# A change to a kernel

A Trainium2 kernel in Tile. Each change is traced through the code before it is run; then its result is given, and at the end why.

## The inputs

From the reference program:

~~~python
D_MODEL = 1024
BATCH = 1
SEQ = 512
DEPTH = 2
CTX_LEN = 256
GRID_W = 64
N_HEADS = 8
QK_NOPE = 64
QK_ROPE = 32
V_DIM = 64
Q_LORA = 256
KV_LORA = 256
ROPE_THETA = 10000.0
Q_BLOCK = 128
ATTN_SCALE = 1.0 / math.sqrt(QK_NOPE + QK_ROPE)
CONV_WIDTH = 512
CONV_K = 3
S5_WIDTH = 512
S5_GROUP = 16
S5_GROUPS = S5_WIDTH // S5_GROUP
S5_STATE = 64
DT_MIN = 1e-3
DT_MAX = 1e-1
N_BRANCH = 3
D_FF = 4 * D_MODEL
EPS = 1e-6
OFF_Q = 0
OFF_KV = OFF_Q + Q_LORA
OFF_PE = OFF_KV + KV_LORA
OFF_CB = OFF_PE + QK_ROPE
OFF_CC = OFF_CB + CONV_WIDTH
OFF_CX = OFF_CC + CONV_WIDTH
OFF_S5 = OFF_CX + CONV_WIDTH
OFF_G = OFF_S5 + S5_WIDTH
IN_COLS = OFF_G + N_BRANCH * D_MODEL
kernel_name = 'hybrid_mla_shortconv_s5_dit_block'
~~~

The reference program's inputs, by name, type and shape:

~~~text
x: float32 [1, 512, 1024]
c: float32 [1, 1024]
ctx: float32 [1, 256, 1024]
c_ctx: float32 [1024]
ada_w: float32 [2, 1024, 6144]
ada_b: float32 [2, 6144]
norm_mix: float32 [2, 1024]
w_in: float32 [2, 1024, 5664]
mla_q_norm: float32 [2, 256]
mla_w_uq: float32 [2, 256, 768]
mla_kv_norm: float32 [2, 256]
mla_w_ukv: float32 [2, 256, 1024]
mla_w_o: float32 [2, 512, 1024]
conv_w: float32 [2, 3, 512]
conv_w_out: float32 [2, 512, 1024]
s5_a_re: float32 [2, 2, 32, 64]
s5_a_im: float32 [2, 2, 32, 64]
s5_log_dt: float32 [2, 2, 32]
s5_b_re: float32 [2, 2, 32, 64, 16]
s5_b_im: float32 [2, 2, 32, 64, 16]
s5_c_re: float32 [2, 2, 32, 16, 64]
s5_c_im: float32 [2, 2, 32, 16, 64]
s5_d: float32 [2, 512]
s5_w_glu: float32 [2, 512, 2048]
w_out: float32 [2, 1024, 1024]
norm_mlp: float32 [2, 1024]
mlp_w1: float32 [2, 1024, 4096]
mlp_w2: float32 [2, 4096, 1024]
norm_final: float32 [1024]
~~~

## The kernel

This version passes the check below. Parts that the changes do not touch are left out, as marked.

~~~python
import math
from contextlib import ExitStack
import numpy as np
import concourse.bass as bass
import concourse.tile as tile
from concourse import mybir
from concourse._compat import with_exitstack
F32 = mybir.dt.float32
F32R = mybir.dt.float32r
I32 = mybir.dt.int32
AF = mybir.ActivationFunctionType
OP = mybir.AluOpType
AX = mybir.AxisListType
PSUM = bass.MemoryType.PSUM
DRAM = bass.MemoryType.DRAM
D = 1024
KD = D // 128
NL = 512
NCX = 256
NTOK = NL + NCX
HEADS = 8
G = 32
CH = 16
T = 8
NCHUNK = NTOK // T
NCC = NCX // T
DFF = 4096
EPS = 1e-6
O_Q, O_KV, O_PE, O_CB, O_CC, O_CX, O_S5, O_G = 0, 256, 512, 544, 1056, 1568, 2080, 2592
SCALE = 1.0 / math.sqrt(96.0)
MAGIC = 12582912.0
V_MIX, V_MLP, V_CONV, V_Q, V_KV, V_C = 0, 16, 32, 56, 60, 64
NVEC = 80
NSLAB = 39
NWR, NWH = 5, 4
# ... lines 36 to 48 stand in the diff
                  s5_log_dt, s5_b_re, s5_b_im, s5_c_re, s5_c_im, s5_d, s5_w_glu, w_out, norm_mlp, mlp_w1,
                  mlp_w2, norm_final, rope, out, dbg=None):
    nc = tc.nc
    mark = dbg or (lambda *a: None)
    cst = ctx.enter_context(tc.tile_pool(name="cst", bufs=1))
    big = ctx.enter_context(tc.tile_pool(name="big", bufs=1))
    wpool = ctx.enter_context(tc.tile_pool(name="wts", bufs=2))
    slabs = ctx.enter_context(tc.tile_pool(name="slabs", bufs=NSLAB))
    sm = ctx.enter_context(tc.tile_pool(name="sm", bufs=2))
    psum = ctx.enter_context(tc.tile_pool(name="psum", bufs=2, space=PSUM))
    dram = ctx.enter_context(tc.tile_pool(name="dram", bufs=1, space=DRAM))
    def slab(name, dt=F32):
        return slabs.tile([128, NTOK], dt, name=name, tag="slab")
    def psA(name="psA"):
        return psum.tile([128, 1024], F32, name=name, tag="psA", bufs=2)
    def psB(name="psB"):
        return psum.tile([128, 512], F32, name=name, tag="psB", bufs=4)
    def psN(n):
        return psA() if n > 512 else psB()
    def f32(ap):
        return ap.bitcast(F32)
    ident = cst.tile([128, 128], F32, name="ident")
    nc.gpsimd.memset(ident, 0.0)
    nc.gpsimd.affine_select(ident[:], ident[:], compare_op=OP.not_equal, fill=1.0, base=0,
# ... lines 73 to 76 left out
    for o, src, n in ((V_MIX, norm_mix, 16), (V_MLP, norm_mlp, 16), (V_CONV, conv_w, 24), (V_Q, mla_q_norm, 4),
                      (V_KV, mla_kv_norm, 4), (V_C, c, 8), (V_C + 8, c_ctx, 8)):
        s = src if len(src.shape) == 1 else src.rearrange(
            {2: "a b -> (a b)", 3: "a b c -> (a b c)"}[len(src.shape)])
        nc.sync.dma_start(rows[o:o + n, 0:128], s.rearrange("(n p) -> n p", p=128))
    nc.sync.dma_start(rows[0:96, 128:256], ada_b.rearrange("l (n p) -> (l n) p", p=128))
    ptv = psB()
    nc.tensor.transpose(ptv[:, 0:NVEC], rows[0:NVEC, 0:128], ident[0:NVEC, 0:NVEC])
    nc.tensor.transpose(ptv[:, 128:224], rows[0:96, 128:256], ident[0:96, 0:96])
# ... lines 86 to 89 left out
    cz = cst.tile([128, KD, 32], F32, name="cz")
    nc.vector.memset(cz, 0.0)
    sgc = sm.tile([128, 16], F32, name="sgc")
    nc.scalar.activation(sgc, vec[:, V_C:V_C + 16], AF.Sigmoid)
    nc.vector.tensor_mul(cz[:, :, 0:2].rearrange("p k s -> p s k"),
                         vec[:, V_C:V_C + 16].rearrange("p (s k) -> p s k", s=2),
                         sgc.rearrange("p (s k) -> p s k", s=2))
    asp = [dram.tile([4, 128, NTOK], F32, name=f"asp{l}") for l in range(2)]
    xsp = dram.tile([KD, 128, NTOK], F32, name="xsp")
    vsp = [dram.tile([4, 128, NTOK], F32, name=f"vsp{l}") for l in range(2)]
    zsc = [dram.tile([G, 128, NCHUNK], F32, name=f"zsc{l}") for l in range(2)]
    ysc = [dram.tile([G, 128, NCHUNK], F32, name=f"ysc{l}") for l in range(2)]
# ... lines 102 to 109 stand in the diff
        return wpool.tile([128, 1024], F32R, name="wl", tag="wl", bufs=NWH)
    class Weights:
        def __init__(self, n, loads):
            self.n, self.loads = n, loads
        def load(self):
            self.raw = wraw()
            self.loads(self.raw)
        def split(self):
            self.hi, self.lo = whi(), wlo()
            nc.scalar.activation(self.hi[:, :self.n], self.raw[:, :self.n], AF.Copy)
            look.get("lo", nc.vector).tensor_sub(self.lo[:, :self.n], self.raw[:, :self.n], f32(self.hi[:, :self.n]))
        def cols(self, o, stride, nk):
            return [[w[:, o + k * stride:o + k * stride + 128] for k in range(nk)] for w in (self.hi, self.lo)]
    def block(src):
        nk, ncol = src.shape[0] // 128, src.shape[1]
        return Weights(nk * ncol, lambda raw: nc.sync.dma_start(
            raw[:, :nk * ncol].rearrange("p (k c) -> p k c", k=nk), src.rearrange("(k p) c -> p k c", p=128)))
    steps = []
    look = {"load": 4, "split": 2, "cap": 4}
    def step(fn, w=None, hold=False):
        steps.append((fn, w, hold))
    def emit():
        ws = [w for _, w, _ in steps if w is not None]
        done = {"load": 0, "split": 0, "live": 0}
        c = -1
        def ahead():
            while done["load"] < min(len(ws), c + 1 + look["load"]):
                ws[done["load"]].load()
                done["load"] += 1
            while done["split"] < len(ws) and (done["split"] <= c or (
                    done["split"] <= c + look["split"] and done["live"] < look["cap"])):
                if done["split"] == done["load"]:
                    break
                ws[done["split"]].split()
                done["split"] += 1
# ... lines 145 to 157 left out
    class Background:
# ... lines 159 to 162 left out
        def step(self, n=1):
            while n > 0 and self.q:
                try:
                    next(self.q[0])
# ... lines 167 to 172 left out
    def staged(items, *stages):
        st = [dict() for _ in items]
        for t in range(len(items) + len(stages) - 1):
            for s in reversed(range(len(stages))):
                if 0 <= t - s < len(items):
                    stages[s](items[t - s], st[t - s])
            yield
    def segs(nt):
        return ((0, NL),) if nt == NL else ((0, NL), (NL, NTOK))
    def mm_hi(ps, w, ah, sg, o=0):
# ... lines 183 to 187 left out
    def mm_lo(ps, w, al, sg, o=0):
# ... lines 189 to 191 left out
                nc.tensor.matmul(ps[:, s - o:e - o], w[0][k], al[k][:, s:e], start=False, stop=(k == n - 1))
    def mm3(ps, w, ah, al, sg, o=0):
        mm_hi(ps, w, ah, sg, o)
        mm_lo(ps, w, al, sg, o)
    def split(src, hi, lo):
        nc.scalar.activation(hi, src, AF.Copy)
        nc.vector.tensor_sub(lo, src, f32(hi))
    modT = [cst.tile([128, 48, 2], F32, name=f"mod{l}") for l in range(2)]
# ... lines 200 to 216 stand in the diff
    def ada_out(i, st):
        l, n, _ = i
        pt = psB()
        for b in range(2):
            nc.tensor.transpose(pt[:, b * 128:(b + 1) * 128], st["ev"][:, b * 128:(b + 1) * 128], ident)
        dst = modT[l][:, 2 * n:2 * n + 2, :]
        nc.vector.reduce_sum(dst, pt[:, 0:256].rearrange("p (b j r) -> p b r j", b=2, j=4)[:, :, 0:2, :], axis=AX.X)
        nc.vector.tensor_add(dst, dst, adab[:, l, 2 * n:2 * n + 2, None].to_broadcast([128, 2, 2]))
        if n // 4 in (1, 4):
            w, k = n // 16, 2 * (n % 4)
# ... lines 227 to 234 stand in the diff
        nc.vector.tensor_scalar(v, ss, scale, EPS, op0=OP.mult, op1=OP.add)
        nc.vector.tensor_scalar(y.bitcast(I32), v.bitcast(I32), -0.5, 1597463007.0, op0=OP.mult, op1=OP.add)
        for _ in range(3):
            nc.vector.tensor_mul(t, y, y)
            nc.vector.scalar_tensor_tensor(t, t, -0.5, v, op0=OP.mult, op1=OP.mult)
            nc.vector.scalar_tensor_tensor(y, t, 1.5, y, op0=OP.add, op1=OP.mult)
        return y
    def col_stats(acc, s, e, scale):
        ps = psB()
# ... lines 244 to 247 left out
        return rsqrt_(ps[:, 0:2 * n].rearrange("p (j t) -> p j t", t=2)[:, :, 0], n, scale)
    def bcast(r, n):
        ps = psN(n * 128)
        for j in range(n):
            nc.tensor.transpose(ps[:, j * 128:(j + 1) * 128], r[:, j:j + 1].to_broadcast([128, 128]), ident)
        return ps
    def modulate(l, w, X, rb, segments, xh, xl, ks=range(KD), lag=MLAG):
        sh = modT[l][:, 24 * w:24 * w + 8, :]
        ts = {}
        def hi(k):
            t = ts[k] = slab("t")
            for s, e, i in segments:
                nc.vector.scalar_tensor_tensor(t[:, s:e], X[:, k, s:e], amod[l][:, w, k, i:i + 1], rb(s, e),
                                               op0=OP.mult, op1=OP.mult)
                nc.scalar.activation(xh[k][:, s:e], t[:, s:e], AF.Identity, bias=sh[:, k, i:i + 1])
                if k % 2:
                    nc.scalar.activation(t[:, s:e], t[:, s:e], AF.Identity, bias=sh[:, k, i:i + 1])
        def lo(k):
            t = ts.pop(k)
            for s, e, i in segments:
                if k % 2:
                    nc.gpsimd.tensor_sub(xl[k][:, s:e], t[:, s:e], f32(xh[k][:, s:e]))
                else:
                    nc.vector.scalar_tensor_tensor(xl[k][:, s:e], t[:, s:e], sh[:, k, i:i + 1],
                                                   f32(xh[k][:, s:e]), op0=OP.add, op1=OP.subtract)
        ks = list(ks)
        for i in range(len(ks) + lag):
            if i < len(ks):
                hi(ks[i])
            if i >= lag:
                lo(ks[i - lag])
    def sq_acc(acc, src, s, e, first):
        if first:
            nc.scalar.activation(acc[:, s:e], src, AF.Square)
        else:
            q = slab("sq")
            nc.scalar.activation(q[:, s:e], src, AF.Square)
            nc.vector.tensor_add(acc[:, s:e], acc[:, s:e], q[:, s:e])
    arec = [cst.tile([128, 2, 2, G], F32, name=f"arec{l}") for l in range(2)]
# ... lines 287 to 292 stand in the diff
                              src[l].rearrange("d g p -> g d p"))
        nc.sync.dma_start(rw[64:96, 0:16], s5_d[l].rearrange("(g c) -> g c", c=CH))
        pt = psB()
        nc.tensor.transpose(pt[:, 0:64], rw[0:64, 0:128], ident[0:64, 0:64])
        nc.tensor.transpose(pt[0:16, 128:160], rw[64:96, 0:16], ident[64:96, 64:96])
        wk, pw = slab("s5wk"), slab("s5pw")
        nt_ = [0]
        def tl(n=1):
            o = nt_[0]
            nt_[0] += n * G
            assert nt_[0] <= NTOK
            return wk[:, o:o + n * G]
        ar, ai, dT, dt, mag, sn, cs, den, s_, c_, m_, u_ = (tl() for _ in range(12))
        ta, tb = tl(4), tl(4)
        z, n, r, q = (ta[:, i * G:i * G + G] for i in range(4))
        z2, n2, r2, q2 = (tb[:, i * G:i * G + G] for i in range(4))
        P = pw[:, 0:576].rearrange("p (k m g) -> p k m g", k=9, m=2)
        fr, fi, dTk = (pw[:, 576 + G * i:576 + G * i + G] for i in range(3))
        ve.tensor_copy(ar, pt[:, 0:32])
        ve.tensor_copy(ai, pt[:, 32:64])
        ve.tensor_copy(dTk[0:16], pt[0:16, 128:160])
        for dd in range(2):
            nc.sync.dma_start(dt[64 * dd:64 * dd + 64], s5_log_dt[l, dd].partition_broadcast(64))
        def weave(*chains):
            chains = list(chains)
            while chains:
                for c_ in list(chains):
                    if next(c_, c_) is c_:
                        chains.remove(c_)
        def exp_(o, src, z, n, r, q):
            yield ve.tensor_scalar(z, src, -87.0, 88.0, op0=OP.max, op1=OP.min)
# ... lines 324 to 327 left out
            yield ve.tensor_scalar(q, r, 1.0 / 5040, None, op0=OP.mult)
            for f in (720, 120, 24, 6, 2, 1):
                yield ve.scalar_tensor_tensor(q, q, 1.0 / f, r, op0=OP.add, op1=OP.mult)
            yield ve.tensor_scalar(n.bitcast(I32), n, 127.0, 8388608.0, op0=OP.add, op1=OP.mult)
            yield ve.scalar_tensor_tensor(o, q, 1.0, n, op0=OP.add, op1=OP.mult)
        def den_():
            yield ve.tensor_mul(den, ar, ar)
# ... lines 335 to 340 stand in the diff
        def mag_():
            yield ve.tensor_mul(mag, dt, ar)
            yield from exp_(mag, mag, z2, n2, r2, q2)
        def angle():
            yield ve.tensor_mul(z, dt, ai)
            yield ve.tensor_scalar(n, z, 2.0 / math.pi, MAGIC, op0=OP.mult, op1=OP.add)
            yield ve.tensor_scalar(n, n, MAGIC, None, op0=OP.subtract)
# ... lines 348 to 391 left out
        def cmul(*a, **k):
            for _ in cmul_(*a, **k):
                pass
        ve.tensor_mul(P[:, 1, 0], mag, cs)
        ve.tensor_mul(P[:, 1, 1], mag, sn)
        gp.memset(P[:, 0, 0], 1.0)
        gp.memset(P[:, 0, 1], 0.0)
        def powers():
            for i, k in ((1, 1), (2, 2), (4, 4)):
                v = lambda t: t[:, 0:k * G].rearrange("p (k g) -> p k g", k=k)
                a = [P[:, i, m, None, :].to_broadcast([128, k, G]) for m in range(2)]
                yield from cmul_(P[:, i + 1:i + 1 + k, 0], P[:, i + 1:i + 1 + k, 1], *a, P[:, 1:1 + k, 0],
                                 P[:, 1:1 + k, 1], s=(v(ta), v(tb)))
        def factor():
            ni = P[:, 1, 1]
            yield ve.tensor_scalar(m_, P[:, 1, 0], -1.0, None, op0=OP.add)
            yield ve.tensor_mul(mag, ni, ar)
            yield ve.tensor_mul(c_, ni, ai)
            yield ve.tensor_mul(s_, m_, ar)
            yield ve.tensor_mul(u_, m_, ai)
            yield ve.tensor_add(s_, s_, c_)
            yield ve.tensor_sub(mag, mag, u_)
            yield ve.tensor_mul(fr, s_, den)
            yield ve.tensor_mul(fi, mag, den)
        weave(powers(), factor())
        A = arec[l]
        for m in range(2):
            gp.tensor_copy(A[:, 0, m], P[:, 8, 0])
# ... lines 420 to 512 stand in the diff
    SEG1 = ((0, 256), (256, NL))
    E = {}
    def new_xn():
        E["xh"], E["xl"] = [slab("xh", F32R) for _ in range(KD)], [slab("xl", F32R) for _ in range(KD)]
# ... lines 517 to 522 stand in the diff
        xt = wraw()
        src = x[0, j * 128:(j + 1) * 128] if j < 4 else ctx_in[0, (j - 4) * 128:(j - 3) * 128]
        nc.sync.dma_start(xt, src)
        pt = psA()
        for k in range(KD):
            nc.tensor.transpose(pt[:, k * 128:(k + 1) * 128], xt[:, k * 128:(k + 1) * 128], ident)
        if j % 3 == 2:
            nc.vector.tensor_copy(X[:, :, j * 128:(j + 1) * 128], pt.rearrange("p (k t) -> p k t", k=KD))
        else:
# ... lines 532 to 543 stand in the diff
            for p, (wp, ap) in enumerate(((0, 0), (1, 0), (0, 1))):
# ... lines 545 to 566 stand in the diff
    bg.add(prep0)
    def rot_cols(v, o):
        s = v[:, :, o:o + 32].rearrange("p k (a b f) -> p k a b f", a=2, b=2)
        d = v[:, :, o + 32:o + 64].rearrange("p k (a b f) -> p k a b f", a=2, b=2)
        for a in range(2):
            nc.gpsimd.tensor_scalar(d[:, :, a, 0], s[:, :, a, 1], -1.0, None, op0=OP.mult)
            nc.gpsimd.tensor_copy(d[:, :, a, 1], s[:, :, a, 0])
    def roped(d, t):
        nc.gpsimd.tensor_mul(t[64:96, 0:NL], d[96:128, 0:NL], ropt[96:128, :])
        nc.gpsimd.tensor_mul(d[64:96, 0:NL], d[64:96, 0:NL], ropt[64:96, :])
        nc.gpsimd.tensor_add(d[64:96, 0:NL], d[64:96, 0:NL], t[64:96, 0:NL])
    def first_blocks(blocks, SEG, xargs, done):
        l, w, acc = xargs
        ps = {}
        def hi(i):
            def f(wt):
                ps[i] = psA()
                mm_hi(ps[i], wt.cols(0, 128, KD), E["xh"], SEG[:1])
            return f
        def mid():
            E["rc"] = col_stats(E[acc], *SEG[1], 1.0 / D)
# ... lines 588 to 590 left out
        def rest(release):
            s, e = SEG[1]
            rb = bcast(E["rc"], (e - s) // 128)
            modulate(l, w, E["X"], lambda a, b: rb[:, 0:b - a], [(s, e, 1 if s >= NL else 0)], E["xh"], E["xl"])
            for i in range(2):
                mm_lo(ps[i], blocks[i].cols(0, 128, KD), E["xl"], SEG[:1])
            for i in range(2):
                mm3(ps[i], blocks[i].cols(0, 128, KD), E["xh"], E["xl"], SEG[1:])
# ... lines 599 to 601 left out
    def layer(l):
        nt = NTOK if l == 0 else NL
        sg = segs(nt)
        sgA = segs(NTOK)
        SEG = SEG0 if l == 0 else SEG1
        nq = nt // 128
        win = lambda o: block(w_in[l, :, o:o + 128])
# ... lines 609 to 611 left out
        def win_mm(w, sgm):
            ps = psN(sgm[-1][1])
            mm3(ps, w.cols(0, 128, KD), E["xh"], E["xl"], sgm)
# ... lines 615 to 627 left out
        def lat_norm(nm, vcol, ntm):
            rb = bcast(L[nm][3], ntm // 128)
            hs, ls = [], []
            for t in range(2):
# ... lines 632 to 636 left out
                split(z[:, :ntm], h[:, :ntm], lo[:, :ntm])
# ... lines 638 to 643 left out
        def spill_x():
            for k in range(KD):
                nc.sync.dma_start(xsp[k], E["X"][:, k])
            if l == 0:
                bg.step(PR[1])
        if l == 0:
            step(lambda: [lat_in("kv", i, NTOK)(kvp[i]) for i in range(2)])
        else:
            first_blocks([win(O_KV), win(O_KV + 128)], SEG0, (l, 0, "acc"),
                         [lat_in("kv", 0, NTOK), lat_in("kv", 1, NTOK)])
        step(spill_x)
        bgq = (lambda: bg.step(PR[1])) if l == 0 else (lambda: None)
        step(lat_step("q", 0, nt, sg), win(O_Q))
        step(lambda: (lat_stats("kv", NTOK), bgq()))
        step(lat_step("q", 1, nt, sg), win(O_Q + 128))
        step(lambda: (lat_norm("kv", V_KV, NTOK), bgq()))
        def pe_load(raw):
            rv = raw.rearrange("p (k c) -> p k c", k=KD)
            nc.gpsimd.memset(rv[:, :, 0:64], 0.0)
            nc.sync.dma_start(rv[:, :, 64:96], w_in[l, :, O_PE:O_PE + 32].rearrange("(k p) c -> p k c", p=128))
            rot_cols(rv, 64)
        def pe_mm(w):
            ps = win_mm(w, sgA)
            KQ = L["KQ"] = big.tile([128, KD, NTOK], F32R, name="KQ", tag="X")
            L["pe"], rt = slab("pe"), slab("rt")
            nc.scalar.activation(L["pe"][64:128], ps[64:128, 0:NTOK], AF.Copy)
            roped(L["pe"], rt)
            L["KT"] = [KQ[:, i] for i in range(4)] + [slab("kt", F32R) for _ in range(4)]
        def pe_split():
            KT, pe = L["KT"], L["pe"]
            for i in range(4):
                nc.scalar.activation(KT[2 * i][64:96, :], pe[64:96], AF.Copy)
# ... lines 676 to 678 left out
        def s5_in(t):
            def f(w):
                ps = win_mm(w, sgA)
                z = slab("z")
                zv = z.rearrange("p (i c) -> p i c", i=T)
                nc.scalar.activation(zv[:, ::-1, NCC:], ps[:, 0:NL].rearrange("p (c i) -> p i c", i=T), AF.Copy)
                nc.vector.tensor_copy(zv[:, ::-1, 0:NCC], ps[:, NL:NTOK].rearrange("p (c i) -> p i c", i=T))
                for g in range(8):
                    nc.sync.dma_start(zsc[l][t * 8 + g].rearrange("(i h) c -> h i c", i=T), zv[16 * g:16 * g + 16])
            return f
        s5w = [win(O_S5 + t * 128) for t in range(4)]
        step(s5_in(0), s5w[0])
        step(lambda: (lat_norm("q", V_Q, nt), pe_split(), bgq(), look.update(load=1, split=1)))
        step(s5_in(1), s5w[1])
        def conv_c(w):
            ps = win_mm(w, sg)
            L["zc"] = slab("zc")
            nc.scalar.activation(L["zc"][:, :nt], ps[:, :nt], AF.Copy)
# ... lines 697 to 721 left out
        conv_blocks[3:3] = [(s5_in(2), s5w[2])]
        conv_blocks[7:7] = [(s5_in(3), s5w[3])]
# ... lines 724 to 727 left out
        def values_load(h):
            def f(raw):
                rv = raw[:, 0:512].rearrange("p (k h c) -> p k h c", k=2, h=4)
                for k in range(2):
                    nc.sync.dma_start(rv[:, k], wkv[:, k, h:h + 4, 64:128])
            return Weights(512, f)
        def values(h):
            def f(w):
# ... lines 736 to 739 left out
                for tp in range(3):
                    ps = psB()
                    for t2 in range(2):
                        tt = 2 * tp + t2
                        for k in range(2):
                            for i, (a, w_) in enumerate(((kvh, vh), (kvl, vh), (kvh, vl))):
# ... lines 746 to 749 left out
                    for i in range(4):
                        o = vt[h + i].rearrange("p (t m c) -> p t m c", t=6, m=2)[:, 2 * tp:2 * tp + 2]
                        nc.scalar.activation(o[:, :, 0], pv[:, :, i], AF.Copy)
                        nc.vector.tensor_sub(o[:, :, 1], pv[:, :, i], f32(o[:, :, 0]))
            return f
        def keys_load(h):
            def f(raw):
                rv = raw[:, 0:256].rearrange("p (k h c) -> p k h c", k=2, h=2)
                for k in range(2):
                    nc.sync.dma_start(rv[:, k], wkv[:, k, h:h + 2, 0:64])
# ... lines 760 to 770 left out
        def queries_load(h):
            def f(raw):
                rv = raw[:, 0:256].rearrange("p (k c) -> p k c", k=2)
# ... lines 774 to 786 left out
        units = [(0, range(6)), (1, range(6))] + ([(2, range(4, 6))] if l == 0 else [])
        def scores(h, half, kts):
            k0, k1 = kts[0] * 128, kts[-1] * 128 + 128
# ... lines 790 to 799 left out
                st = sm.tile([128, 2], F32, name="st", bufs=4)
# ... lines 801 to 807 left out
        def turned(kts, P):
            out_ = []
            for kp in range(0, len(kts), 2):
                pt = psB()
# ... lines 812 to 876 left out
        if l == 0:
            step(lambda: (bg.drain(), bg.add(ada(0, range(8, 24)))))
# ... lines 879 to 909 left out
        def drive_mm(q, st):
            if q == 0:
                E["W"] = big.tile([128, 2, G, NCHUNK], F32, name="W", tag="X")
            W = E["W"]
            for m in range(2):
# ... lines 915 to 919 left out
                wv = W[:, m, 4 * q:4 * q + 4]
# ... lines 921 to 933 left out
        def recur():
# ... lines 935 to 937 left out
            W = E["W"]
# ... lines 939 to 979 left out
        def branch(b, wsrc, after, late=None):
# ... lines 981 to 1001 left out
        def read_load(q, st):
# ... lines 1003 to 1009 left out
            W = E["W"]
            st["so"] = slab("so")
            sv = st["so"].rearrange("p (m g c) -> p m g c", m=2, g=4)
            wv = W[:, :, 4 * q:4 * q + 4]
# ... lines 1014 to 1051 left out
        def conv_ready():
# ... lines 1053 to 1064 left out
            bg.add(staged(list(range(8)), read_load, read_mm))
            bg.add(staged(list(range(4)), gelu_load, lambda t, st: None, gelu))
# ... lines 1067 to 1069 left out
        def s5_ready():
            bg.drain()
            L["b"] = ([], [])
            for t in range(4):
                a, b = slab("gh", F32R), slab("gl", F32R)
                split(L["ge"][t][:, :nt], a[:, :nt], b[:, :nt])
                L["b"][0].append(a)
                L["b"][1].append(b)
        def glu_w(ft):
            def f(raw):
                rv = raw.rearrange("p (z k c) -> p z k c", z=2, k=4)
                for z in range(2):
                    nc.sync.dma_start(rv[:, z], s5_w_glu[l, :, z * D + ft * 128:z * D + ft * 128 + 128].rearrange(
# ... lines 1083 to 1098 left out
        def merged(fts):
            M = L.setdefault("mhl", ([], []))
            for ft in fts:
                a, b = slab("mh", F32R), slab("ml", F32R)
                split(m[ft][:, :nt], a[:, :nt], b[:, :nt])
                M[0].append(a)
                M[1].append(b)
        def load_x():
            E["X"] = new_x()
            for k in range(KD):
                nc.sync.dma_start(E["X"][:, k, :nt], xsp[k][:, :nt])
# ... lines 1110 to 1113 left out
        for ft in range(KD):
            step(glu(ft), glu_w(ft))
            if ft + GA[l] < KD:
# ... lines 1117 to 1119 left out
            if ft == KD - 2:
                step(lambda: merged(range(KD - 2)))
            elif ft == KD - 1:
                step(lambda: merged(range(KD - 2, KD)))
        tag('wout')
        def residual(ft, ps, w, s, e):
            i = 1 if s >= NL else 0
            X = E["X"]
            nc.vector.scalar_tensor_tensor(X[:, ft, s:e], ps, modT[l][:, 8 * w + ft, i:i + 1], X[:, ft, s:e],
                                           op0=OP.mult, op1=OP.add)
        def wout(ft):
            def f(w):
                ps = psN(nt)
                mm3(ps, w.cols(0, 128, KD), *L["mhl"], sg)
                if ft == 0:
                    E["acc"] = slab("acc")
                for s, e in sg:
                    residual(ft, ps[:, s:e], 2, s, e)
                sq_acc(E["acc"], E["X"][:, ft, :nt], 0, nt, ft == 0)
            return f
        def last_blocks(blocks, cols, acts, w, with_acc, nxt):
            def part(i, si, wt):
                s, e = SEG[si]
                for ft, o, stride, nk in cols[i]:
                    ps = psB()
                    mm3(ps, wt.cols(o, stride, nk), *acts(), SEG[si:si + 1], o=s)
                    residual(ft, ps[:, 0:e - s], w, s, e)
                    if with_acc:
                        sq_acc(E["acc"], E["X"][:, ft, s:e], s, e, ft == 0)
# ... lines 1149 to 1154 left out
        def norm_steps(ln, w):
            def a():
                E["r0"] = col_stats(E["acc"], *SEG[0], 1.0 / D)
            def b():
                s, e = SEG[0]
                rb = bcast(E["r0"], (e - s) // 128)
                new_xn()
                modulate(ln, w, E["X"], lambda a, b: rb[:, 0:b - a], [(s, e, 0)], E["xh"], E["xl"])
            return [a, b, None, None]
        for ft in range(4):
            step(wout(ft), block(w_out[l, :, ft * 128:(ft + 1) * 128]))
        last_blocks([block(w_out[l, :, ft * 128:(ft + 1) * 128]) for ft in range(4, KD)],
                    [[(ft, 0, 128, KD)] for ft in range(4, KD)], lambda: L["mhl"], 2, True, norm_steps(l, 1))
        tag('mlp')
        NF = 4
        NCK = DFF // (128 * NF)
        w1 = lambda c: block(mlp_w1[l, :, c * 128:(c + 1) * 128])
        H = {}
        def relu2(c):
            def f(ps):
# ... lines 1175 to 1178 left out
                split(r[:, :nt], a[:, :nt], b[:, :nt])
# ... lines 1180 to 1201 left out
        w2 = lambda cc, fp: block(mlp_w2[l, cc * NF * 128:(cc + 1) * NF * 128, fp * 256:(fp + 1) * 256])
        first_blocks([w1(0), w1(1)], SEG, (l, 1, "acc"), [relu2(0), relu2(1)])
        if l == 0:
            step(lambda: (bg.add(s5_prep(1)), bg2.add(ada(1, range(24)))))
        for c in range(2, NF):
            step(up(c), w1(c))
        for cc in range(NCK):
            if cc + 1 < NCK:
                step(up((cc + 1) * NF), w1((cc + 1) * NF))
                for fp in range(KD // 2):
                    step(down(cc, fp), w2(cc, fp))
                for c in range(1, NF):
                    step(up((cc + 1) * NF + c), w1((cc + 1) * NF + c))
        tag('tail')
        step(lambda: (bg.drain(), bg2.drain()))
        cols = [[(2 * fp + i, i * 128, 256, NF) for i in range(2)] for fp in range(KD // 2)]
        last = [w2(NCK - 1, fp) for fp in range(KD // 2)]
        if l == 0:
            step(lambda: E.update(acc=slab("acc")))
            last_blocks(last, cols, acts(NCK - 1), 5, True, norm_steps(1, 0))
        else:
            def final(j, part):
                def f():
                    if part == 0:
                        if j == 0:
                            E["nf"] = wraw()
                            nc.sync.dma_start(E["nf"], norm_final.partition_broadcast(128))
                        pt = E["pt", j] = psA()
                        for k in range(KD):
                            nc.tensor.transpose(pt[:, k * 128:(k + 1) * 128], E["X"][:, k, j * 128:(j + 1) * 128],
                                                ident)
                        junk = slab("junk")
                        ss = sm.tile([128, 2], F32, name="ssf")
                        nc.scalar.activation(junk[:, 0:512], pt[:, 0:512], AF.Square, accum_out=ss[:, 0:1])
                        nc.scalar.activation(junk[:, 0:512], pt[:, 512:1024], AF.Square, accum_out=ss[:, 1:2])
                        nc.vector.tensor_add(ss[:, 0:1], ss[:, 0:1], ss[:, 1:2])
                        r = rsqrt_(ss[:, 0:1], 1, 1.0 / D)
                        o = wraw()
                        nc.vector.scalar_tensor_tensor(o, pt, r, E["nf"], op0=OP.mult, op1=OP.mult)
# ... lines 1241 to 1248 left out
_INS = ["x", "c", "ctx", "c_ctx", "ada_w", "ada_b", "norm_mix", "w_in", "mla_q_norm", "mla_w_uq", "mla_kv_norm",
        "mla_w_ukv", "mla_w_o", "conv_w", "conv_w_out", "s5_a_re", "s5_a_im", "s5_log_dt", "s5_b_re", "s5_b_im",
        "s5_c_re", "s5_c_im", "s5_d", "s5_w_glu", "w_out", "norm_mlp", "mlp_w1", "mlp_w2", "norm_final"]
def rope_table():
    t = np.arange(NL)
# ... lines 1254 to 1256 left out
    ang = np.broadcast_to(ang, (NL, 2, 2, 8)).reshape(NL, 32)
    return np.ascontiguousarray(np.concatenate([np.cos(ang), np.sin(ang)], 1).T.astype(np.float32))
def kernel(**inputs):
    import concourse.bacc as _bacc
    from concourse.bass_utils import run_bass_kernel_spmd as _run
    nc = _bacc.Bacc("TRN2", target_bir_lowering=False, num_devices=1)
    arrays, args = {}, []
    for name in _INS + ["rope"]:
        a = rope_table() if name == "rope" else np.ascontiguousarray(inputs[name])
# ... lines 1266 to 1272 stand in the diff
~~~

## The check

Each version is built for the chip and then run in the instruction-level simulator with its race detector on. The run must end, and the outputs must be finite and agree with the reference within bounds. A version can fail by a data race, a semaphore race, a deadlock, NaN or inf, wrong values, a read of memory that it has not written, or a refusal by the build. The simulator fills memory that was never written with NaN and refuses most reads of bytes that still belong to an earlier tile. Tile gives a tile its slot at its first write; tiles of one tag take their slots in the order in which the code first writes them, while other ready work may be reordered; a deadlock over slots is found when the kernel is built.

## Change 1, to the kernel above

~~~diff
--- before.py
+++ after.py
@@ -36,13 +36,13 @@
 RCUT = (30, 95)
 RSTEP = 12
 NB = 3
-KVL = 6
+AW = 3
 LOP = (0, 1)
 MLAG = 4
 GA = (4, 4)
 DSTEP = 4
 RWAIT = (3, 3)
-PR = (2, 5)
+PR = (1, 3)
 @with_exitstack
 def hybrid_kernel(ctx: ExitStack, tc: tile.TileContext, x, c, ctx_in, c_ctx, ada_w, ada_b, norm_mix, w_in,
                   mla_q_norm, mla_w_uq, mla_kv_norm, mla_w_ukv, mla_w_o, conv_w, conv_w_out, s5_a_re, s5_a_im,
@@ -102,8 +102,6 @@
     tab = [dram.tile([128, G, 5, 128], F32, name=f"tab{l}") for l in range(2)]
     def wraw():
         return wpool.tile([128, 1024], F32, name="wr", tag="wr", bufs=NWR)
-    def wextra():
-        return wpool.tile([128, 1024], F32, name="we", tag="wl", bufs=NWH)
     def whi():
         return wpool.tile([128, 1024], F32R, name="wh", tag="wh", bufs=NWH)
     def wlo():
@@ -200,17 +198,20 @@
     amod = [cst.tile([128, 2, KD, 2], F32, name=f"amod{l}") for l in range(2)]
     def ada_load(i, st):
         l, n, early = i
-        st["raw"] = [wextra() if early and q else wraw() for q in range(2)]
-        for q in range(2):
-            nc.sync.dma_start(st["raw"][q].rearrange("p (k c) -> p k c", k=4),
-                              ada_w[l, q * 512:(q + 1) * 512, n * 256:(n + 1) * 256].rearrange(
-                                  "(k p) c -> p k c", p=128))
+        tiles = [slab("ar") for _ in range(3)] if early else [wraw() for _ in range(2)]
+        per = 3 if early else 4
+        st["raw"] = []
+        for q, t in enumerate(tiles):
+            k0, nk = q * per, min(per, KD - q * per)
+            rv = t[:, 0:nk * 256].rearrange("p (k c) -> p k c", k=nk)
+            nc.sync.dma_start(rv, ada_w[l, k0 * 128:(k0 + nk) * 128, n * 256:(n + 1) * 256].rearrange(
+                "(k p) c -> p k c", p=128))
+            st["raw"] += [rv[:, k] for k in range(nk)]
     def ada_mm(i, st):
         ps = psB()
         for q in range(2):
-            rv = st["raw"][q].rearrange("p (k c) -> p k c", k=4)
             for j in range(4):
-                nc.tensor.matmul(ps[32 * j:32 * j + 32, 0:256], cz[:, 4 * q + j, :], rv[:, j], start=(q == 0),
+                nc.tensor.matmul(ps[32 * j:32 * j + 32, 0:256], cz[:, 4 * q + j, :], st["raw"][4 * q + j], start=(q == 0),
                                  stop=(q == 1), tile_position=(0, 32 * j))
         st["ev"] = sm.tile([128, 256], F32, name="ev", bufs=2)
         nc.scalar.activation(st["ev"], ps[:, 0:256], AF.Copy)
@@ -227,8 +228,8 @@
             o = (V_MIX, V_MLP)[w] + 8 * l + k
             nc.vector.scalar_tensor_tensor(amod[l][:, w, k:k + 2], dst, 1.0,
                                            vec[:, o:o + 2, None].to_broadcast([128, 2, 2]), op0=OP.add, op1=OP.mult)
-    def ada(l, units, early=False):
-        return staged([(l, n, early) for n in units], ada_load, ada_mm, ada_out)
+    def ada(l, units):
+        return staged([(l, n, False) for n in units], ada_load, ada_mm, ada_out)
     def rsqrt_(ss, n, scale):
         w = sm.tile([128, 3, 8], F32, name="rs", bufs=4)
         v, y, t = w[:, 0, :n], w[:, 1, :n], w[:, 2, :n]
@@ -287,6 +288,18 @@
     def s5_prep(l):
         ve = nc.vector
         gp = nc.gpsimd
+        cur = {}
+        def inputs(g8):
+            e1, e2 = cur["next"] = (slab("s5e"), slab("s5f"))
+            gs = slice(g8, g8 + 8)
+            for dd in range(2):
+                h = slice(64 * dd, 64 * dd + 64)
+                for m, src in enumerate((s5_b_re, s5_b_im)):
+                    nc.sync.dma_start(e1[h, 128 * m:128 * m + 128].rearrange("p (g c) -> p g c", g=8),
+                                      src[l, dd, gs].rearrange("g p c -> p g c"))
+            for m, src in enumerate((s5_c_re, s5_c_im)):
+                nc.sync.dma_start(e2[:, 128 * m:128 * m + 128].rearrange("n (d p) -> n d p", d=2),
+                                  src[l, :, gs].rearrange("d g c p -> (g c) d p"))
         rw = slab("s5rows")
         for m, src in enumerate((s5_a_re, s5_a_im)):
             nc.sync.dma_start(rw[32 * m:32 * m + 32, 0:128].rearrange("g (d p) -> g d p", d=2),
@@ -335,6 +348,7 @@
             yield ve.tensor_mul(u_, ai, ai)
             yield ve.tensor_add(den, den, u_)
             yield ve.reciprocal(den, den)
+        inputs(0)
         yield
         weave(exp_(dt, dt, z, n, r, q), den_())
         yield
@@ -420,93 +434,89 @@
         gp.tensor_scalar(A[:, 1, 0], P[:, 8, 1], -1.0, None, op0=OP.mult)
         gp.tensor_copy(A[:, 1, 1], P[:, 8, 1])
         yield
+        pa, pbt = slab("s5pa"), slab("s5pb")
         Pv = P.rearrange("p k m g -> p m g k")
-        w1, w2, w3 = (slab(f"s5w{i}") for i in range(3))
-        sets = [(slab("s5x"), slab("s5y")) for _ in range(NB)]
-        w6 = slab("s5t")
-        pc = w2[:, 0:160].rearrange("p (m g s) -> p m g s", m=2, g=8)
-        pb = w2[:, 160:288].rearrange("p (m g s) -> p m g s", m=2, g=8)
-        bz = [w2[:, 288 + 96 * i:384 + 96 * i].rearrange("p (m n) -> p m n", m=2) for i in range(NB)]
-        gp.memset(w2[:, 0:288 + 96 * NB], 0.0)
-        br, bi, cr, cn, bbr, bbi = (w1[:, 128 * i:128 * i + 128].rearrange("p (g c) -> p g c", g=8) for i in range(6))
-        kbs = {}
-        def inputs(g8):
-            gs = slice(g8, g8 + 8)
-            for dd in range(2):
-                h = slice(64 * dd, 64 * dd + 64)
-                nc.sync.dma_start(br[h], s5_b_re[l, dd, gs].rearrange("g p c -> p g c"))
-                nc.sync.dma_start(bi[h], s5_b_im[l, dd, gs].rearrange("g p c -> p g c"))
-                for m, src in enumerate((s5_c_re, s5_c_im)):
-                    nc.sync.dma_start(w3[:, 128 * m + 64 * dd:128 * m + 64 * dd + 64],
-                                      src[l, dd, gs].rearrange("g c p -> (g c) p"))
+        pc, pb = (t[:, 0:512].rearrange("p (m g s) -> p m g s", m=2, g=G) for t in (pa, pbt))
+        nc.scalar.activation(pc[0:64], Pv[0:64, :, :, 1:9], AF.Copy)
+        nc.scalar.activation(pc[64:128], Pv[64:128, :, :, 8:0:-1], AF.Copy)
+        nc.scalar.activation(pb[0:64], Pv[0:64, :, :, 0:8], AF.Copy)
+        nc.scalar.activation(pb[64:128], Pv[64:128, :, :, 7::-1], AF.Copy)
+        ff = pa[:, 512:608].rearrange("p (i g) -> p i g", i=3)
+        nc.scalar.activation(ff, pw[:, 576:672].rearrange("p (i g) -> p i g", i=3), AF.Copy)
+        sets = [(slab("s5u"), slab("s5v")) for _ in range(NB)]
+        tmp, bzt = slab("s5t"), slab("s5bz")
+        bz = bzt.rearrange("p (g m n) -> p g m n", g=8, m=2)
+        gp.memset(bzt, 0.0)
         def eight(g8):
-            gs = slice(g8, g8 + 8)
+            e1, e2 = cur["next"]
             pt = psB()
             for m in range(2):
-                nc.tensor.transpose(pt[:, m * 128:(m + 1) * 128], w3[:, 128 * m:128 * m + 128], ident)
-            nc.scalar.activation(w1[:, 256:384], pt[:, 0:128], AF.Copy)
-            nc.scalar.activation(w1[:, 384:512], pt[:, 128:256], AF.Copy, scale=-1.0)
-            gp.tensor_copy(pc[0:64, :, :, 0:9], Pv[0:64, :, gs])
-            gp.tensor_copy(pc[64:128, :, :, 1:10], Pv[64:128, :, gs, ::-1])
-            gp.tensor_copy(pb[0:64], Pv[0:64, :, gs, 0:8])
-            gp.tensor_copy(pb[64:128], Pv[64:128, :, gs, 7::-1])
-            bc = lambda a: a[:, gs, None].to_broadcast([128, 8, CH])
-            tm = [w3[:, 256 + 128 * i:384 + 128 * i].rearrange("p (g c) -> p g c", g=8) for i in range(2)]
-            cmul(bbr, bbi, br, bi, bc(fr), bc(fi), tm)
-        def tables(g, st):
+                nc.tensor.transpose(pt[:, m * 128:(m + 1) * 128], e2[:, 128 * m:128 * m + 128], ident)
+            nc.scalar.activation(e1[:, 256:384], pt[:, 0:128], AF.Copy)
+            nc.scalar.activation(e1[:, 384:512], pt[:, 128:256], AF.Copy, scale=-1.0)
+            v = [e1[:, 128 * i:128 * i + 128].rearrange("p (g c) -> p g c", g=8) for i in range(6)]
+            tm = [e2[:, 256 + 128 * i:384 + 128 * i].rearrange("p (g c) -> p g c", g=8) for i in range(2)]
+            bc = lambda i: ff[:, i, g8:g8 + 8, None].to_broadcast([128, 8, CH])
+            cmul(v[4], v[5], v[0], v[1], bc(0), bc(1), tm)
+            for m in range(2):
+                nc.scalar.activation(bz[0:64, :, m, 0:16], v[4 + m][0:64], AF.Copy)
+                nc.scalar.activation(bz[64:128, :, m, 32:48], v[4 + m][64:128], AF.Copy)
+            cur["c"], cur["b"] = v[2:4], v[4:6]
+        def tables(u, st):
+            g = 2 * u
             gg = g % 8
             if gg == 0:
                 eight(g)
-            w4, w5 = sets[g % NB]
-            v2 = lambda t, o, k: t[:, o:o + k * CH].rearrange("p (s c) -> p s c", s=k)
-            pcb = lambda m: pc[:, m, gg, :, None].to_broadcast([128, 10, CH])
-            cb = lambda a: a[:, gg, None, :].to_broadcast([128, 10, CH])
-            c0, c1 = (v2(w4, 320 + 160 * i, 10) for i in range(2))
-            x0, x1 = (v2(w6, 320 * (g % 2) + 160 * i, 10) for i in range(2))
-            gp.tensor_mul(x0, pcb(0), cb(cr))
-            gp.tensor_mul(x1, pcb(1), cb(cn))
-            gp.tensor_mul(c1, pcb(0), cb(cn))
-            ve.tensor_mul(c0, pcb(1), cb(cr))
+            U, V = sets[u % NB]
+            st["c"], st["b"] = cur["c"], cur["b"]
+            four = lambda t, o: t[:, o:o + 256].rearrange("p (g s c) -> p g s c", g=2, s=8)
+            pick = lambda t: [t[:, 0:512].rearrange("p (g m s c) -> p g m s c", g=2, m=2, s=8)[:, :, m]
+                              for m in range(2)]
+            pw_ = lambda t, m: t[:, m, g:g + 2, :, None].to_broadcast([128, 2, 8, CH])
+            ch = lambda a: a[:, gg:gg + 2, None, :].to_broadcast([128, 2, 8, CH])
+            (cr, cn), (c0, c1) = (ch(a) for a in st["c"]), pick(U)
+            x0, x1 = four(U, 512), four(V, 512)
+            gp.tensor_mul(x0, pw_(pc, 0), cr)
+            gp.tensor_mul(x1, pw_(pc, 1), cn)
+            gp.tensor_mul(c1, pw_(pc, 0), cn)
+            ve.tensor_mul(c0, pw_(pc, 1), cr)
             gp.tensor_sub(c1, c1, c0)
             gp.tensor_add(c0, x0, x1)
-            for m, a in enumerate((bbr, bbi)):
-                nc.scalar.activation(bz[g % NB][0:64, m, 0:16], a[0:64, gg], AF.Copy)
-                nc.scalar.activation(bz[g % NB][64:128, m, 32:48], a[64:128, gg], AF.Copy)
-            pbb = lambda m: pb[:, m, gg, :, None].to_broadcast([128, 8, CH])
-            bb = lambda a: a[:, gg, None, :].to_broadcast([128, 8, CH])
-            d0, d1, x0, x1 = (v2(w5, 128 * i, 8) for i in range(4))
-            cmul(d0, d1, pbb(0), pbb(1), bb(bbr), bb(bbi), s=(x0, x1))
-            if gg == 7 and g < G - 1:
-                inputs(g + 1)
-        def taps(g, st):
-            w4, w5 = sets[g % NB]
-            pt = psB()
-            for m in range(2):
-                nc.tensor.transpose(pt[:, m * 128:m * 128 + 128], w5[:, 128 * m:128 * m + 128], ident)
-            pk = pt[:, 256:416]
-            for m in range(2):
-                nc.tensor.matmul(pk[0:48], bz[g % NB][:, m], w4[:, 320 + 160 * m:480 + 160 * m], start=(m == 0),
-                                 stop=(m == 1))
-            wv = w4[:, 0:640].rearrange("p (m n) -> p m n", m=4)[:, :, 16:144]
-            nc.scalar.activation(wv[:, 0:2], pt[:, 0:256].rearrange("p (m n) -> p m n", m=2), AF.Copy)
-            nc.sync.dma_start(tab[l][:, g, 0:4, :], wv)
-            if g % 3 == 0:
-                kbs[0] = slab("kb")
-            kb3 = kbs[0][0:16, 0:720].rearrange("p (g n) -> p g n", g=3)
-            kb = kb3[:, g % 3]
-            nc.scalar.activation(kb[:, 0:128], pk[32:48, 32:160], AF.Copy)
-            nc.scalar.activation(kb[:, 128:240], pk[0:16, 16:128], AF.Copy)
-            ve.tensor_add(kb[:, 112:128], kb[:, 112:128], pk[0:16, 0:16])
-            ve.scalar_tensor_tensor(kb[:, 112:128], ident[0:16, 0:16], dTk[0:16, g:g + 1], kb[:, 112:128],
-                                    op0=OP.mult, op1=OP.add)
-            if g % 3 == 2 or g == G - 1:
-                n = g % 3 + 1
-                for i in range(T):
-                    nc.sync.dma_start(tab[l][16 * i:16 * i + 16, g - n + 1:g + 1, 4, :],
-                                      kb3[:, 0:n, i * 16:(8 + i) * 16])
-        inputs(0)
+            cmul(*pick(V), pw_(pb, 0), pw_(pb, 1), *(ch(a) for a in st["b"]), s=(four(tmp, 0), four(tmp, 256)))
+            if gg == 4 and g + 4 < G:
+                inputs(g + 4)
+        def taps(u, st):
+            g = 2 * u
+            U, V = sets[u % NB]
+            pt, pk = psB(), psB()
+            for i in range(4):
+                nc.tensor.transpose(pt[:, i * 128:i * 128 + 128], V[:, 128 * i:128 * i + 128], ident)
+            center = pk[0:16, 256:288].rearrange("p (g c) -> p g c", g=2)
+            for i in range(2):
+                for m in range(2):
+                    nc.tensor.matmul(pk[0:48, 128 * i:128 * i + 128], bz[:, (g + i) % 8, m],
+                                     U[:, 256 * i + 128 * m:256 * i + 128 * m + 128], start=(m == 0), stop=(m == 1))
+                for m in range(2):
+                    nc.tensor.matmul(center[:, i], st["b"][m][:, (g + i) % 8], st["c"][m][:, (g + i) % 8],
+                                     start=(m == 0), stop=(m == 1))
+            nc.scalar.activation(V[:, 0:512], pt, AF.Copy)
+            for o, t in ((0, V), (2, U)):
+                nc.sync.dma_start(tab[l][:, g:g + 2, o:o + 2, :],
+                                  t[:, 0:512].rearrange("p (g m n) -> p g m n", g=2, m=2))
+            kbt = slab("kb")
+            kb = kbt[0:16, 0:480].rearrange("p (g n) -> p g n", g=2)
+            pkv = pk[:, 0:256].rearrange("p (g n) -> p g n", g=2)
+            nc.scalar.activation(kb[:, :, 0:112], pkv[32:48, :, 16:128], AF.Copy)
+            nc.scalar.activation(kb[:, :, 128:240], pkv[0:16, :, 0:112], AF.Copy)
+            for i in range(2):
+                ve.scalar_tensor_tensor(kb[:, i, 112:128], ident[0:16, 0:16], ff[0:16, 2, g + i:g + i + 1],
+                                        center[:, i], op0=OP.mult, op1=OP.add)
+            for i in range(2):
+                w = kb[:, i, 0:128]
+                w = bass.AP(tensor=w.tensor, offset=w.offset, ap=[list(w.ap[0]), [16, T], [1, 128]])
+                nc.sync.dma_start(tab[l][:, g + i, 4, :].rearrange("(i c) n -> c i n", i=T), w)
         yield
-        yield from staged(list(range(G)), tables, *[lambda g, st: None] * (NB - 2), taps)
+        yield from staged(list(range(G // 2)), tables, *[lambda u, st: None] * (NB - 2), taps)
     def new_x(dt=F32):
         return big.tile([128, KD, NTOK], dt, name="X", tag="X")
     SEG0 = ((0, NL), (NL, NTOK))
@@ -517,6 +527,8 @@
     mark('setup')
     prep0 = s5_prep(0)
     next(prep0)
+    first = [(0, n, True) for n in (0, 4, 1, 5, 2, 6, 3, 7)]
+    ast = [dict() for _ in range(8)]
     X = E["X"] = new_x()
     ss0 = sm.tile([128, 8], F32, name="ss0", bufs=1)
     for j in range(6):
@@ -532,12 +544,21 @@
             nc.scalar.activation(X[:, :, j * 128:(j + 1) * 128], pt.rearrange("p (k t) -> p k t", k=KD), AF.Copy)
         junk = whi()
         nc.scalar.activation(junk, xt, AF.Square, accum_out=ss0[:, j:j + 1])
-        next(prep0)
+        if 0 < j < 5:
+            next(prep0)
+    kvw = [block(w_in[0, :, O_KV + i * 128:O_KV + (i + 1) * 128]) for i in range(2)]
+    for u in range(8):
+        if u == AW:
+            for w in kvw:
+                w.load()
+        ada_load(first[u], ast[u])
+    next(prep0)
     rb0 = slab("rb0")
     nc.scalar.activation(rb0, bcast(rsqrt_(ss0[:, 0:6], 6, 1.0 / D), 6)[:, 0:NTOK], AF.Copy)
     new_xn()
-    kvw = [block(w_in[0, :, O_KV + i * 128:O_KV + (i + 1) * 128]) for i in range(2)]
     kvp = [psA() for _ in range(2)]
+    def mod0(k):
+        modulate(0, 0, X, lambda s, e: rb0[:, s:e], [(0, NL, 0), (NL, NTOK, 1)], E["xh"], E["xl"], (k, k + 1), 0)
     def kv_part(k):
         for i in range(2):
             w, a = kvw[i].cols(0, 128, KD), (E["xh"][k], E["xl"][k])
@@ -545,22 +566,24 @@
                 for s, e in SEG0:
                     nc.tensor.matmul(kvp[i][:, s:e], w[wp][k], a[ap][:, s:e], start=(k == 0 and p == 0),
                                      stop=(k == KD - 1 and p == 2))
-    for t, _ in enumerate(ada(0, (0, 4, 1, 5, 2, 6, 3, 7), True)):
-        if t == 1:
-            for w in kvw:
-                w.load()
-        if t == 2:
-            for w in kvw:
-                w.split()
-        if t in (3, 5, 7, 9):
-            modulate(0, 0, X, lambda s, e: rb0[:, s:e], [(0, NL, 0), (NL, NTOK, 1)], E["xh"], E["xl"],
-                     (t - 3, t - 2), 0)
+    for w in kvw:
+        w.split()
+    for u in range(8):
+        ada_mm(first[u], ast[u])
+        if u > 0:
+            ada_out(first[u - 1], ast[u - 1])
+        if u in (2, 4, 6):
+            mod0(u - 2)
         for _ in range(PR[0]):
             next(prep0)
-        if t >= KVL and (t - KVL) % 2 == 0:
-            kv_part(t - KVL)
-            kv_part(t - KVL + 1)
-    for k in range(10 - KVL + (10 - KVL) % 2, KD):
+        if u >= 4 and u % 2 == 0:
+            kv_part(u - 4)
+            kv_part(u - 3)
+    ada_out(first[7], ast[7])
+    mod0(6)
+    for k in range(4, KD):
+        if k % 2 == 0:
+            next(prep0)
         kv_part(k)
     ropt = cst.tile([128, NL], F32, name="ropt")
     nc.sync.dma_start(ropt[64:128, :], rope)
@@ -1266,7 +1289,7 @@
         arrays[f"in_{name}_dram"] = a
         args.append(nc.dram_tensor(f"in_{name}_dram", a.shape, mybir.dt.from_np(a.dtype), kind="ExternalInput").ap())
     args.append(nc.dram_tensor("out_0_dram", (1, NL, D), F32, kind="ExternalOutput").ap())
-    with tile.TileContext(nc) as tc:
+    with tile.TileContext(nc, schedule_with_timeline_sim=True) as tc:
         hybrid_kernel(tc, *args)
     r = _run(nc, [arrays], core_ids=[0])
     return r.results[0]["out_0_dram"]
~~~

### Trace

1. The hunks, in order.
 - Constants: `KVL` gives way to `AW = 3`, and `PR` goes from (2, 5) to (1, 3).
 - `wextra` (tag "wl") is removed.
 - `ada_load`/`ada_mm`: early units use three "ar" slabs instead of two [128, 1024] tiles.
 - `ada` loses `early`.
 - `s5_prep`: `inputs` moves up and takes two slabs per eight groups. It is first called before the first `yield` shown.
 - Table body: new slabs `pa`, `pbt`, `sets`, `tmp`, `bzt`. Units become pairs of groups, and taps use two psB banks. The `kb` DMAs use a hand-built access pattern.
 - Prologue: explicit loops over `first` and `ast`.
 - `TileContext` gains a scheduling argument.

2. Early weights. With `per = 3`, q = 0 covers k 0..2, q = 1 covers 3..5, and q = 2 has k0 = 6, nk = 2. Each row needs at most 768 columns, which is the slab width. `st["raw"]` holds eight views, and `st["raw"][4 * q + j]` pairs with `cz[:, 4 * q + j, :]`. In the non-early case nk = 4 twice gives the same list. The indices agree.

3. Slots. After the eight loads there are 24 "ar" slabs, plus `wk`, `pw`, `e1`, `e2` and then `rb0`, about 29 of 39. Each `ada_mm` frees three. By u = 2, nine are free again, while `mod0(0)` takes two xh, two xl and brief t slabs, and the prep adds roughly ten over several units. No prologue point found exceeds 39. Later pressure depends on lines left out, so no deadlock is claimed.

4. Prologue order. `mod0(u - 2)` runs at u = 2, 4, 6 for k pairs 0, 2, 4, then `mod0(6)`. At u = 4, `kv_part(0)` and `kv_part(1)` read pairs written at u = 2; u = 6 uses k 2 and 3; the tail loop takes k 4..7. `amod` and shift for pair 0 need units 0 and 4, which are items 0 and 1 of `first`; `ada_out` of item 1 runs at u = 2 before `mod0(0)`. Pair 6 needs items 6 and 7, and `ada_out(first[7], ...)` precedes `mod0(6)`. This closes.

5. Coefficient tables. `pc` is 2·32·8 = 512 columns of `pa`: forward P^1..P^8, backward P^8..P^1. Old `wv` took slots 1..8 of ten, which are the same powers. `pb` matches the old `pb`. These copies read P, written in full by `powers()` and the two memsets.

6. Is everything that the next copy reads written? `ff = pa[:, 512:608]` is filled by `nc.scalar.activation(ff, pw[:, 576:672]..., AF.Copy)` on all 128 partitions. The source is `fr, fi, dTk = (pw[:, 576 + G * i:576 + G * i + G] for i in range(3))`, so columns 576..607 are `fr`, 608..639 `fi`, 640..671 `dTk`. `fr` and `fi` are written whole by `factor()`. `dTk` has one printed writer: `ve.tensor_copy(dTk[0:16], pt[0:16, 128:160])`. Partitions 16..127 of columns 640..671 have no writer. P ends at column 576 and `wk` is another slab, so neither covers them. The passing code read only `dTk[0:16, g:g + 1]`.

7. Could another line cover those bytes? `gp.memset(P[:, 0, 0], 1.0)` and its neighbour stay inside P. Lines 348 to 391 are left out; the printed lines around them give no sign of a write to `dTk`. On the printed code the copy reads 112 partitions × 32 columns that the tile `pw` never wrote. In layer 0 `pw` is among the first slabs written, so the bytes hold the NaN fill. In layer 1 the slab is recycled, so they belong to an earlier tile, a read which the simulator refuses. Later readers touch only `ff[0:16, 2, ...]`, so the bad values would not reach the output, but the read itself happens.

8. Tap columns. Backward columns 16:128 of `pkv` hold P^7..P^1 and go to kb 0:112; forward 0:112 hold P^1..P^7 and go to 128:240. The center adds both halves of P^0, with `dTk` added through `ident`. This equals the old kernel row. All groups in bank `pk` open and stop one after another. The PSUM page of the Trainium skill says that `first_mm` clears bits and not data, so finished columns survive.

9. The hand-built pattern: offset of `kb[:, i, 0:128]`, step 16 × 8, then 128; the last element is 112 + 127 = 239, inside the 240 of that group. Dim 0 is kept, and the destination has shape c 16, i 8, n 128. It is in bounds and ordered by shape.

10. Lifetime of `bz`. One tile of 8·2·48 = 768 columns replaces NB rotating copies. `staged` has three stages because NB = 3, so taps lag tables by two and run first within a step.
 - t = 0: `tables(0)` calls `eight(0)`.
 - t = 4: `taps(2)` (groups 4, 5), then `tables(4)` with g = 8, gg = 0, calling `eight(8)`, which rewrites `bz[0:64, :, m, 0:16]` and `bz[64:128, :, m, 32:48]` for all eight groups.
 - t = 5: `taps(3)`, g = 6, reads `bz[:, 6, m]` and `bz[:, 7, m]`, which now hold groups 14 and 15.
 - Last trip: t = 17, `taps(15)`, groups 30 and 31, with no later `eight`, so those are right.

11. Does anything save step 10? `st["b"]` and `st["c"]` are kept per unit, so the center is right, but the lag-1 to lag-7 taps of groups 6, 7, 14, 15, 22 and 23 multiply C by another group's B. Tile keeps program order here, so the result is wrong on every schedule and finite. That is a second, independent fault, seen only when outputs are compared.

12. Remaining places. `e1` of the next eight is written at gg = 4 into fresh slabs while `cur["c"]` still names the old ones, and `eight` switches later; this closes. `schedule_with_timeline_sim=True` is a builder option about which the Trainium skill does not say anything.

13. Weighing. Two faults are certain on the printed lines. The `ff` copy of never-written `dTk` partitions comes first, during table setup, before any tap is formed. The stale `bz` would give wrong values at the end. The first stop is forecast at the unwritten read. It could instead be reported as NaN on the way, or, if the simulator tolerated the copied fill, the wrong taps would decide.

Verdict before the run: it reads memory that it has not written, or goes out of bounds (chance of passing: 3 in 100).

### Result

The version read memory that it had not written, or went out of bounds.

~~~text
RuntimeError: Attempt to read data for sbuf tensor s5pw_128 (id: 21) accessed memory that's partially uninitialized
~~~

## Trying a fix

Step 6 found this: `s5pw_128` is the slab `pw`, and "partially uninitialized" fits `dTk`, columns 640 to 671, written only on partitions 0 to 15 but copied whole into `ff`. The copy needs its written extent; step 11's stale `bz` entries need per-unit filling.

~~~diff
--- before.py
+++ after.py
@@ -443,5 +443,6 @@
         nc.scalar.activation(pb[64:128], Pv[64:128, :, :, 7::-1], AF.Copy)
         ff = pa[:, 512:608].rearrange("p (i g) -> p i g", i=3)
-        nc.scalar.activation(ff, pw[:, 576:672].rearrange("p (i g) -> p i g", i=3), AF.Copy)
+        nc.scalar.activation(ff[:, 0:2], pw[:, 576:640].rearrange("p (i g) -> p i g", i=2), AF.Copy)
+        nc.scalar.activation(ff[0:16, 2], dTk[0:16], AF.Copy)
         sets = [(slab("s5u"), slab("s5v")) for _ in range(NB)]
         tmp, bzt = slab("s5t"), slab("s5bz")
@@ -459,7 +460,4 @@
             bc = lambda i: ff[:, i, g8:g8 + 8, None].to_broadcast([128, 8, CH])
             cmul(v[4], v[5], v[0], v[1], bc(0), bc(1), tm)
-            for m in range(2):
-                nc.scalar.activation(bz[0:64, :, m, 0:16], v[4 + m][0:64], AF.Copy)
-                nc.scalar.activation(bz[64:128, :, m, 32:48], v[4 + m][64:128], AF.Copy)
             cur["c"], cur["b"] = v[2:4], v[4:6]
         def tables(u, st):
@@ -470,4 +468,7 @@
             U, V = sets[u % NB]
             st["c"], st["b"] = cur["c"], cur["b"]
+            for m in range(2):
+                nc.scalar.activation(bz[0:64, gg:gg + 2, m, 0:16], st["b"][m][0:64, gg:gg + 2], AF.Copy)
+                nc.scalar.activation(bz[64:128, gg:gg + 2, m, 32:48], st["b"][m][64:128, gg:gg + 2], AF.Copy)
             four = lambda t, o: t[:, o:o + 256].rearrange("p (g s c) -> p g s c", g=2, s=8)
             pick = lambda t: [t[:, 0:512].rearrange("p (g m s c) -> p g m s c", g=2, m=2, s=8)[:, :, m]
~~~

`ff` now copies `fr` and `fi` whole and `dTk` on its 16 written partitions, the only ones read. `bz` becomes a ring of four units: `taps(u)` runs two steps after `tables(u)`, and `tables(u + 4)` is the next writer of that pair. No slab is added, so the slot count stands. The remaining risk is a fault that the early stop hid, perhaps in the hand-built `kb` pattern or in left-out lines; a pass is likelier than not. Chance of passing: 79 in 100.

The patched version passed the check.

The pass confirms that narrowing the copy into `ff` ended the refused read; the patched version was not run on a chip. That hunk cures the fault at its source. By the code, the per-unit `bz` copies cure the stale entries as well, but no run tested them alone, so the pass does not prove them. No part of the change is undone; the price is more and smaller `bz` copies.

## Why change 1 failed

The deciding rule, from the check's description, is that a version can fail by a read of memory that it has not written; for a copy such as this one, every byte it reads must have been written, used later or not. The old kernel was safe because it read only `dTk[0:16, g:g + 1]`.

For `bz`, program order makes each read see the latest write before it, so an entry may be rewritten only after its last reader; the `NB` rotating copies gave that before.

On a chip the wide copy would only carry stray values into `ff[16:128, 2]`, which nothing reads, so by the code only the checker objects to it.

The trace in hindsight. The forecast was right, and step 6 decided it. Step 7's assumption about left-out lines 348 to 391 is borne out by the message.

Steps 10 and 11 hold on recount: t = 4 calls `eight(8)`, and t = 5 runs `taps(3)` on groups 6 and 7 from the rewritten `bz`. What no run shows is that the comparison would flag this. The failing version stopped too early, and the patched version has the `bz` copies moved, so step 11's "seen only when outputs are compared" and step 13's "the wrong taps would decide" stay unproven. The size of that error was not measured, and a check with bounds may let it through.

Step 3 left slot pressure open; the patched version shows no deadlock. Step 5 credits all of P to `powers()` and the two memsets, but `P[:, 1]` is written by `ve.tensor_mul(P[:, 1, 0], mag, cs)` and `ve.tensor_mul(P[:, 1, 1], mag, sn)`; P is still written in full, so its conclusion stands.

To carry over. When several fields written separately are merged into one wide copy, compare the copy's partition and column range with each field's writer, since a field filled on only 16 partitions makes the full-height read uninitialized even if nothing uses the rest.
